# A change to a kernel

A Trainium2 kernel in Tile. Each change is traced through the code before it is run; then its result is given, and at the end why.

## The inputs

From the reference program:

~~~python
D_MODEL = 1024
BATCH = 1
SEQ = 1024
DEPTH = 2
CHUNK = 64
N_MIXERS = 2
EPS = 1e-6
RET_HEADS = 4
RET_QK_DIM = D_MODEL // RET_HEADS
RET_V_DIM = 2 * D_MODEL // RET_HEADS
RET_QK_WIDTH = RET_HEADS * RET_QK_DIM
RET_WIDTH = RET_HEADS * RET_V_DIM
ROPE_BASE = 10000.0
ATT_HEADS = 16
ATT_HEAD_DIM = 2 * D_MODEL // ATT_HEADS
ATT_WIDTH = ATT_HEADS * ATT_HEAD_DIM
LEFT_CHUNKS = 8
BAND = (LEFT_CHUNKS + 1) * CHUNK
MAX_REL = 2 * CHUNK
N_RET_LAYERS = (DEPTH + 1) // 2
N_ATT_LAYERS = DEPTH // 2
DEPTH_2 = 1
POOL_WINDOWS = (2, 4, 8, 16)
POOL_WIDTH = D_MODEL // 2
POOL_GROUP = POOL_WIDTH // len(POOL_WINDOWS)
N_HEADS = 8
QK_NOPE = 64
QK_ROPE = 32
QK_HEAD = QK_NOPE + QK_ROPE
V_HEAD = 64
ATTN_WIDTH = N_HEADS * V_HEAD
Q_LORA = D_MODEL // 4
KV_LORA = D_MODEL // 8
MIX_WIDTH = POOL_WIDTH + ATTN_WIDTH
IN_SPLITS = (POOL_WIDTH, POOL_WIDTH, Q_LORA, KV_LORA, QK_ROPE, ATTN_WIDTH)
IN_WIDTH = sum(IN_SPLITS)
ROPE_THETA = 10000.0
Q_BLOCK = 128
def setup_inputs(seed=0):
    out = dict(first_inputs(seed))
    for name, value in second_inputs(seed + 1).items():
        if name != "x":
            out[name + "_2"] = value
    return out
def setup_inputs(seed=0):
    import zlib
    import numpy as np
    out = dict(_drawn_inputs(seed))
    spreads = {}
    factors = {'att_q_g': 8.0,
     'att_k_g': 8.0,
     'att_rel_bias': 2.772,
     'ada_b_2': 6.256,
     'norm_g_2': 6.959,
     'pool_scale_2': 8.0,
     'g_q_lat_2': 8.0,
     'w_uq_2': 5.587,
     'g_kv_lat_2': 8.0,
     'g_qnorm_2': 8.0,
     'g_knorm_2': 8.0}
    for name, (base, spread) in spreads.items():
        noise = np.random.default_rng([zlib.crc32(name.encode()), seed]).standard_normal(out[name].shape)
        drawn = base * np.exp(spread * noise) if base else spread * noise
        out[name] = __import__('jax').numpy.asarray(drawn.astype(out[name].dtype))
    for name, factor in factors.items():
        out[name] = (out[name] * factor).astype(out[name].dtype)
    return out
~~~

## The kernel

This version passes the check below. Parts that the changes do not touch are left out, as marked.

~~~python
import itertools
import math
from contextlib import ExitStack
import numpy as np
import concourse.bass as bass
import concourse.tile as tile
from concourse import mybir
from concourse.masks import make_identity
from concourse._compat import with_exitstack
F32 = mybir.dt.float32
F32R = mybir.dt.float32r
I32 = mybir.dt.int32
# ... lines 13 to 15 left out
DRAM = bass.MemoryType.DRAM
PSUM = bass.MemoryType.PSUM
P = 128
S = 1024
D = 1024
NT = S // P
# ... lines 22 to 30 left out
def _split_const(v, bits, n):
    parts = []
    for _ in range(n - 1):
        e = math.floor(math.log2(abs(v)))
        q = 2.0 ** (e - bits + 1)
        part = math.floor(v / q) * q
        parts.append(part)
        v -= part
    parts.append(float(np.float32(v)))
    return parts
PI_PARTS = _split_const(TWO_PI, 8, 4)
def _shape_consts():
# ... lines 43 to 55 stand in the diff
    edge = np.ones((4, 16), np.float32)
    for gi, w in enumerate((2, 4, 8, 16)):
        for t in range(8):
            lo, hi = max(t - w // 2, 0), t + (w - w // 2)
            edge[gi, t] = w / (hi - lo)
            tt = S - 8 + t
            lo, hi = tt - w // 2, min(tt + (w - w // 2), S)
            edge[gi, 8 + t] = w / (hi - lo)
    return {"k_dec": dec, "k_inv0": inv0, "k_inv2": inv2, "k_edge": edge.reshape(1, 64)}
_CONSTS = _shape_consts()
GAMMA = [1.0 - 2.0 ** (-5.0 - h) for h in range(4)]
@with_exitstack
def trio_kernel(ctx: ExitStack, tc: tile.TileContext, a: dict, out: bass.AP):
    nc = tc.nc
    uid = [0]
    def nm(s):
        uid[0] += 1
        return f"{s}_{uid[0]}"
    hp = ctx.enter_context(tc.tile_pool(name="hp", bufs=16))
    gp = ctx.enter_context(tc.tile_pool(name="gp", bufs=1))
    pst = {}
    dp = ctx.enter_context(tc.tile_pool(name="dp", bufs=1, space=DRAM))
    PS_MAIN = {"pj": 3, "ot": 1, "b1": 2, "b2": 1}
    PS_ATT = {"ot": 1, "b1": 3, "b2": 2}
    def open_psum(cfg):
        g = tc.tile_pool(name=nm("ps"), bufs=1, space=PSUM, reuse_waits="tile")
# ... lines 82 to 84 left out
    def bank(tag="pj"):
        return pst["ps"].tile([P, 512], F32, tag=tag, name=nm(tag), bufs=pst["cfg"][tag])
    def bank2():
        return pst["ps"].tile([P, 2, 512], F32, tag="b2", name=nm("b2"), bufs=pst["cfg"]["b2"])
    open_psum(PS_MAIN)
    def f5(cols=512):
        return gp.tile([P, 512], F32, tag="f5", name=nm("f5"), bufs=6)[:, :cols]
# ... lines 92 to 98 stand in the diff
    nc.vector.memset(ones, 1.0)
    nhalf = col(8, "nhalf")
    nc.vector.memset(nhalf, -0.5)
    halfpi = col(1, "halfpi")
    nc.vector.memset(halfpi, math.pi / 2)
    def tt(eng, o, i0, i1, op):
        eng.tensor_tensor(o, i0, i1, op=op)
    def sub_lo(eng, lo, src, hi):
        return eng.tensor_tensor(lo, src, hi.bitcast(F32), op=ALU.subtract)
    def rows_to_cols(dst, dram_rows, n, raw=False):
        r = gp.tile([32, P], F32, tag="rows", name=nm("rows"), bufs=2)
        nc.sync.dma_start(r[:n], dram_rows)
        ps = bank("b1")
        nc.tensor.transpose(ps[:, :n], r[:n, :], ident[:n, :n])
        nc.vector.tensor_copy(dst, ps[:, :n])
    def rstd_of(dst, ssq, inv_n, n):
        t = small(8)
        nc.gpsimd.tensor_scalar(t[:, :n], ssq, inv_n, EPS, op0=ALU.mult, op1=ALU.add)
        nc.gpsimd.tensor_tensor(dst, t[:, :n], nhalf[:, :n], op=ALU.pow)
    def stage(shape):
        return gp.tile(shape, F32, tag="wst", name=nm("wst"), bufs=2)
    def w_tile(shape):
        return (gp.tile(shape, F32R, tag="whi", name=nm("whi"), bufs=4),
                gp.tile(shape, F32R, tag="wlo", name=nm("wlo"), bufs=4))
    def split_w(st, shape, eng=None):
# ... lines 124 to 127 left out
    def load_w(src):
        for k0 in range(0, KB, 4):
            st = stage([P, 4, 256])
# ... lines 131 to 141 left out
        for _ in g:
            pass
    def merge(ga, ta, gb, tb, rest=False):
        done_a = done_b = 0.0
        while True:
            first = done_a / ta <= done_b / tb
            c = next(ga if first else gb, None)
            if c is None:
                if not rest:
                    drain(gb if first else ga)
                return
            if first:
                done_a += c
            else:
                done_b += c
# ... lines 157 to 159 left out
    def proj_t(hT, src, done):
        bg_slot()
        wt = list(load_w(src))
        for half in range(2):
            tk = slice(half * 512, half * 512 + 512)
            ps = [bank() for _ in range(2)]
            for k0, (hi, lo) in wt:
                for cb in range(2):
                    cs = slice(cb * P, cb * P + P)
# ... lines 169 to 175 left out
    def proj_n(hT, src, done):
        bg_slot()
        wt = list(load_w(src))
        for th in range(2):
            ps = [bank().rearrange("p (t c) -> p t c", t=2) for _ in range(2)]
            for k0, (hi, lo) in wt:
                for t4 in range(4):
                    t = 4 * th + t4
                    tk = slice(t * P, t * P + P)
                    o = ps[t4 // 2][:, t4 % 2, :]
# ... lines 186 to 191 left out
                    yield 0.65
                    if k0 == KB - 2 and t % 2 == 1:
                        done(2 * th + t4 // 2, ps[t4 // 2])
    def silu_cols(c_ap, name):
        cc = col(8, name)
        rows_to_cols(cc, c_ap.rearrange("o (k p) -> (o k) p", p=P), 8)
        th = small(8)
        nc.scalar.activation(th, cc, AF.Tanh, scale=0.5)
        cs = col(8, name + "s")
        nc.vector.scalar_tensor_tensor(cs, th, 1.0, cc, op0=ALU.add, op1=ALU.mult)
# ... lines 202 to 208 stand in the diff
            (eng or nc.sync).dma_start(st, src[:, 2 * k2:2 * k2 + 2, c0:c0 + 512])
            for i in range(2):
                k = 2 * k2 + i
                if k == 0:
                    nc.vector.tensor_scalar(acc, st[:, 0, :], cs[:, 0:1], None, op0=ALU.mult)
                else:
                    nc.vector.scalar_tensor_tensor(acc, st[:, i, :], cs[:, k:k + 1], acc, op0=ALU.mult, op1=ALU.add)
        br = (alloc() if alloc else gp.tile([P, 2, 512], F32, tag="ast", name=nm("ast"), bufs=1))[0:1, 0, :]
        nc.sync.dma_start(br, b[:, c0:c0 + 512])
        nc.vector.tensor_tensor(acc[0:1, :], acc[0:1, :], br, op=ALU.add)
        return acc
    def ada_cols(acc):
        ps = bank("b1")
        for i in range(4):
            nc.tensor.matmul(ps[:, i:i + 1], acc[:, i * P:i * P + P], ones[:, 0:1], start=True, stop=True)
        return ps
    mods = {}
    def ada_prep(l, c_ap, g_ap):
        mods[l] = dict(cs=silu_cols(c_ap, f"c{l}"), A=col(8, f"A{l}"), B=col(8, f"B{l}"), ng=col(8, f"ng{l}"))
        rows_to_cols(mods[l]["ng"], g_ap.rearrange("o (k p) -> (o k) p", p=P), 8)
    def ada_col_steps(l, w, b, alloc=None, eng=None):
        m = mods[l]
        for c in range(2):
            sl = slice(4 * c, 4 * c + 4)
            acc = ada_chunk(m["cs"], w, b, 1024 + 512 * c, alloc, eng)
# ... lines 234 to 236 left out
            acc = ada_chunk(m["cs"], w, b, 512 * c, alloc, eng)
# ... lines 238 to 240 left out
    def ada_gate_steps(l, w, b, gscale=1.0):
        g = gp.tile([P, D], F32, tag="gate", name=nm("gate"))
        mods[l]["gate"] = g
        for c in range(2):
            acc = ada_chunk(mods[l]["cs"], w, b, 2048 + 512 * c)
# ... lines 246 to 267 left out
    def norm_pair(pool, l, hT, xts, tp):
        m = mods[l]
        xns = []
        ssq = small(8)
# ... lines 272 to 275 left out
        rs = small(8)
# ... lines 277 to 293 left out
    def load_wout(src, nk, c, colscale, alloc, wt, eng=None):
        cs = slice(512 * c, 512 * c + 512)
        for kp in range(nk // 2):
            st = stage([P, 2, 512])
            nc.sync.dma_start(st, src[:, 2 * kp:2 * kp + 2, cs])
            for i in range(2):
                k = 2 * kp + i
                hi, lo = alloc(k)
                if colscale is None:
                    nc.scalar.copy(hi, st[:, i, :])
                    sub_lo(eng or nc.vector, lo, st[:, i, :], hi)
                else:
                    sc = colscale[:, k:k + 1]
                    nc.scalar.activation(hi, st[:, i, :], AF.Copy, scale=sc)
                    nc.vector.scalar_tensor_tensor(lo, st[:, i, :], sc, hi.bitcast(F32),
                                                   op0=ALU.mult, op1=ALU.subtract)
                wt.append((hi, lo))
            yield 1.0
# ... lines 312 to 314 left out
    def split_y(y, yf, n):
        nc.scalar.copy(y[:, 0], yf)
        sub_lo(nc.gpsimd if n % 2 else nc.vector, y[:, 1], yf, y[:, 0])
    def f5y():
        return f5().rearrange("p (k c) -> p k c", k=4)
# ... lines 320 to 328 stand in the diff
                nc.tensor.matmul(ps, y[:, 0, i, :], hi, start=(k == 0), stop=False)
                nc.tensor.matmul(ps, y[:, 0, i, :], lo, start=False, stop=False)
                nc.tensor.matmul(ps, y[:, 1, i, :], hi, start=False, stop=(k == nk - 1))
                if i % 2:
                    yield 1.3
        done(t, ps)
    def out_first(l, w_out, nk, ys, x_src, x_dst, colscale, env):
        wt = []
        drain(load_wout(w_out.rearrange("(k p) n -> p k n", p=P), nk, 0, colscale, hp_page, wt))
        def done(t, ps):
            rows = slice(t * P, t * P + P)
            tmp = f5()
            nc.vector.tensor_tensor(tmp, ps, mods[l]["gate"][:, 0:512], op=ALU.mult)
            xo = f5()
            nc.sync.dma_start(xo, x_src[rows, 0:512])
            nc.vector.tensor_tensor(xo, xo, tmp, op=ALU.add)
            nc.scalar.dma_start(x_dst[rows, 0:512], xo)
        for t in range(NT):
            yield from out_rows(nk, wt, ys, lambda: env["yt"](), t, done)
    def out_second(l, w_out, nk, ys, x_src, x_dst, colscale, nxt, first, env):
        cs = slice(512, 1024)
        with tc.tile_pool(name=nm("po"), bufs=1, reuse_waits="tile") as po:
            def alloc(k):
                if k < 4:
# ... lines 353 to 360 stand in the diff
            hT = alloc_hT() if nxt is not None else None
            xts = {}
            def done(t, ps):
                rows = slice(t * P, t * P + P)
                tmp = f5()
                nc.vector.tensor_tensor(tmp, ps, mods[l]["gate"][:, cs], op=ALU.mult)
                if nxt is None:
                    xo = f5()
                    nc.sync.dma_start(xo, x_src[rows, cs])
                    nc.vector.tensor_tensor(xo, xo, tmp, op=ALU.add)
                    nc.scalar.dma_start(x_dst[rows, cs], xo)
                    return
                xt = po.tile([P, D], F32, tag="xt", name=nm("xt"), bufs=2)
                nc.sync.dma_start(xt[:, :512], x_dst[rows, :512])
                nc.sync.dma_start(xt[:, 512:], x_src[rows, cs])
                nc.vector.tensor_tensor(xt[:, 512:], xt[:, 512:], tmp, op=ALU.add)
                nc.scalar.dma_start(x_dst[rows, cs], xt[:, 512:])
                xts[t] = xt
                if t % 2 == 1:
                    norm_pair(po, nxt, hT, [xts[t - 1], xts[t]], t // 2)
            for t in range(NT):
                drain(out_rows(nk, wt, ys, env["yt"], t, done))
        return hT
    def trig(ang, cos, sin, k):
        for _ in range(2):
# ... lines 386 to 389 left out
        nc.vector.tensor_scalar(ang, ang, 3.1415925, -3.1415925, op0=ALU.min, op1=ALU.max)
        nc.scalar.activation(sin, ang, AF.Sin)
        nc.scalar.activation(k, ang, AF.Abs)
# ... lines 393 to 399 stand in the diff
    hT = alloc_hT()
    with tc.tile_pool(name="l0", bufs=1, reuse_waits="tile") as lp:
        cosT = lp.tile([P, S], F32, tag="cs", name="cosT", bufs=2)
        sinT = lp.tile([P, S], F32, tag="cs", name="sinT", bufs=2)
        sg_st = [dp.tile([S, 512], F32, name=f"sg0_{h}") for h in range(4)]
        def qk_tile(dt=F32R):
            return lp.tile([P, S], dt, tag="qk", name=nm("qk"), bufs=8)
        x_tiles = []
        for t in range(NT):
            xt = qk_tile(F32)
            nc.scalar.dma_start(xt, x0[t * P:t * P + P, :])
            x_tiles.append(xt)
        m = mods[0]
        ab = lp.tile([P, 16], F32, tag="ab", name="ab")
        rows_to_cols(ab, a["ada_b"][0:1, 0:2048].rearrange("o (k p) -> (o k) p", p=P), 16)
        nc.vector.tensor_scalar(ab[:, 8:16], ab[:, 8:16], 1.0, None, op0=ALU.add)
# ... lines 416 to 422 stand in the diff
                    st = lp.tile([P, 2, 512], F32, tag="v", name=nm("ada0"), bufs=8)
                    nc.sync.dma_start(st, src[:, 2 * k2:2 * k2 + 2, c0:c0 + 512])
                    for i in range(2):
                        k = 2 * k2 + i
                        if k == 0:
                            nc.vector.tensor_scalar(acc, st[:, 0, :], m["cs"][:, 0:1], None, op0=ALU.mult)
                        else:
                            nc.vector.scalar_tensor_tensor(acc, st[:, i, :], m["cs"][:, k:k + 1], acc,
                                                           op0=ALU.mult, op1=ALU.add)
                ps = ada_cols(acc)
# ... lines 433 to 438 left out
        for tp in range(NT // 2):
            xns = x_tiles[2 * tp:2 * tp + 2]
            ssq = small(8)
            for i, xt in enumerate(xns):
                for j in range(2):
                    jk = f5()
                    nc.scalar.activation(jk, xt[:, 512 * j:512 * j + 512], AF.Square,
                                         accum_out=ssq[:, 2 * i + j:2 * i + j + 1])
# ... lines 447 to 450 left out
            rs = small(8)
# ... lines 452 to 454 left out
        def turn_x(k, q4, ps):
# ... lines 456 to 461 left out
            else:
                nc.scalar.activation(tmp, ps, AF.Identity, scale=A, bias=B)
            tk = slice(512 * q4, 512 * q4 + 512)
            nc.scalar.copy(hT[k][0][:, tk], tmp)
            return sub_lo(nc.vector if q4 or k % 2 else nc.gpsimd, hT[k][1][:, tk], tmp, hT[k][0][:, tk])
        for k in range(4):
            for q4 in range(2):
                turn_x(k, q4, bank("b1"))
        w = a["ret_w_in"][0]
        ada_prep(1, a["c"], a["norm_g"][1:2])
        bg.append(ada_col_steps(1, a["ada_w"][1], a["ada_b"][1:2]))
        bg.append(ada_gate_steps(0, a["ada_w"][0], a["ada_b"][0:1]))
        def gate_proj(h):
            for c in range(2):
                def done(tp, ps, c=c):
                    th = f5().rearrange("p (t c) -> p t c", t=2)
                    nc.scalar.activation(th, ps, AF.Tanh, scale=0.5)
                    nc.vector.scalar_tensor_tensor(th, th, 1.0, ps, op0=ALU.add, op1=ALU.mult)
                    nc.sync.dma_start(
                        sg_st[h][256 * tp:256 * tp + 256, 256 * c:256 * c + 256].rearrange("(t p) c -> p t c", p=P), th)
                yield from proj_n(hT, wcols(w, 4096 + 512 * h + 256 * c), done)
# ... lines 483 to 492 stand in the diff
                    tt(nc.vector, t4, p2, cosT[:, tk], ALU.mult)
                    tt(nc.vector, t1, t1, t2, ALU.subtract)
                    tt(nc.vector, t3, t3, t4, ALU.add)
                    for (hi, lo), src in zip(tl, (t1, t3)):
                        nc.scalar.copy(hi[:, tk], src)
                        sub_lo(nc.gpsimd, lo[:, tk], src, hi[:, tk])
                yield from proj_t(hT, wcols(w, base + 256 * h), done)
                res.append(tl)
            vt = [(lp.tile([P, 2, 512], F32R, tag="v", name=nm("vh"), bufs=8),
                   lp.tile([P, 2, 512], F32R, tag="v", name=nm("vl"), bufs=8)) for _ in range(4)]
            for c in range(2):
                cs = slice(256 * c, 256 * c + 256)
                def done(tp, ps, cs=cs):
                    nc.scalar.copy(vt[tp][0][:, :, cs], ps)
                    sub_lo(nc.vector, vt[tp][1][:, :, cs], ps, vt[tp][0][:, :, cs])
# ... lines 508 to 516 stand in the diff
                ps = bank("b1")[:, :256]
                for b, (kt, qt) in enumerate(((kk1, q1), (kk2, q2))):
                    nc.tensor.matmul(ps, kt[0][:, js], qt[0][:, qs], start=(b == 0), stop=False)
# ... lines 520 to 537 stand in the diff
                    isl = slice(P * i, P * i + P)
                    last = j == 2 * p + i
                    nc.tensor.matmul(o[:, i, :], sT[:, 0, isl], vh[:, j % 2, :], start=(j == 0), stop=False)
                    nc.tensor.matmul(o[:, i, :], sT[:, 0, isl], vl[:, j % 2, :], start=False, stop=False)
# ... lines 542 to 552 stand in the diff
                    sg = f5()
                    nc.sync.dma_start(sg, sg_st[h][t * P:t * P + P, :])
                    nc.vector.scalar_tensor_tensor(sg, o[:, i, :], rs[:, i:i + 1], sg, op0=ALU.mult, op1=ALU.mult)
                    res_.append((t, sg))
                return res_
            def store(t, sg):
# ... lines 559 to 568 stand in the diff
                if n < len(seq):
                    p, j = seq[n]
                    live[p, j] = score(p, j)
# ... lines 572 to 579 stand in the diff
                    if pend:
                        store(*pend.pop(0))
                        yield 0.45
                    if j == 2 * p + 1:
                        pend += norm(p, outs[p])
            for x_ in pend:
                store(*x_)
                yield 0.45
        def gate_done(h, c):
            def done(tp, ps):
                th = f5().rearrange("p (t c) -> p t c", t=2)
                nc.scalar.activation(th, ps, AF.Tanh, scale=0.5)
                nc.vector.scalar_tensor_tensor(th, th, 1.0, ps, op0=ALU.add, op1=ALU.mult)
                nc.sync.dma_start(
                    sg_st[h][256 * tp:256 * tp + 256, 256 * c:256 * c + 256].rearrange("(t p) c -> p t c", p=P), th)
            return done
        def first_gate():
            wt = load_w(wcols(w, 4096))
            ps = [bank().rearrange("p (t c) -> p t c", t=2) for _ in range(3)]
            ps.append(bank("ot").rearrange("p (t c) -> p t c", t=2))
            for kp in range(2):
# ... lines 601 to 603 left out
                else:
                    for k in range(4, 8):
                        for q4 in range(2):
                            last = turn_x(k, q4, bank("b1"))
                for tp in range(4):
                    for k0, (hi, lo) in w2:
                        for i in range(2):
                            tk = slice((2 * tp + i) * P, (2 * tp + i) * P + P)
# ... lines 612 to 626 left out
        posi = lp.tile([P, S], I32, tag="v", name="posi", bufs=8)
        nc.sync.dma_start(posi, a["positions"].partition_broadcast(P))
        ang = lp.tile([P, S], F32, tag="v", name="ang", bufs=8)
        kk = lp.tile([P, S], F32, tag="v", name="kk", bufs=8)
# ... lines 631 to 639 stand in the diff
        pc2 = col(8, "pc2")
        nc.vector.tensor_copy(pc2, ps[:, :8])
        inv2 = col(16, "inv2")
        nc.sync.dma_start(inv2, a["k_inv2"].partition_broadcast(P))
        ang2 = f5(128).rearrange("p (t c) -> p t c", t=NT)
        k2 = f5(128).rearrange("p (t c) -> p t c", t=NT)
        nc.vector.tensor_tensor(ang2, pc2.unsqueeze(2).to_broadcast([P, NT, 16]),
                                inv2.unsqueeze(1).to_broadcast([P, NT, 16]), op=ALU.mult)
# ... lines 648 to 650 left out
        rows_to_cols(gn, a["ret_gn_g"].rearrange("o (k p) -> (o k) p", p=P), 16)
        nc.vector.tensor_scalar(gn, gn, 0.5, None, op0=ALU.mult)
        res = []
        drain(qkv_proj(0, res))
# ... lines 655 to 670 stand in the diff
    hT = out_second(*po_args, 1, first, env)
    w = a["att_w_in"][0]
    rbd = dp.tile([16, P, 768], F32, name="rbd")
    rb1 = dp.tile([16, 768], F32, name="rb1")
    with tc.tile_pool(name="l1", bufs=1, reuse_waits="tile") as lp:
# ... lines 676 to 684 left out
        rows = gp.tile([32, P], F32, tag="rows", name=nm("rows"), bufs=2)
        nc.sync.dma_start(rows[0:1], a["att_q_g"])
        nc.sync.dma_start(rows[1:2], a["att_k_g"])
        ps = bank("b1")
        nc.tensor.transpose(ps[:, :2], rows[:2], ident[:2, :2])
# ... lines 690 to 696 left out
        def head_proj(h, res):
            hc = slice(h * P, h * P + P)
            tl = [(lp.tile([P, S], F32R, tag="qk", name=nm("qk"), bufs=8),
                   lp.tile([P, S], F32R, tag="qk", name=nm("qk"), bufs=8)) for _ in range(2)]
            def done_qk(tp, ps):
                ssq = small(8)
# ... lines 703 to 707 left out
                rs = small(8)
# ... lines 709 to 731 left out
            vh = lp.tile([P, NT, P], F32R, tag="v", name=nm("vh"), bufs=4)
            vl = lp.tile([P, NT, P], F32R, tag="v", name=nm("vl"), bufs=4)
            sgt = lp.tile([P, S], F32, tag="sg", name=nm("sg"), bufs=2)
# ... lines 735 to 765 left out
        def attention(h, res):
# ... lines 767 to 774 left out
            def score(t):
                j0 = max(0, t - 4)
                n_k = (t + 1 - j0) * P
                ts_ = slice(t * P, t * P + P)
# ... lines 779 to 786 left out
                st = lp.tile([P, 640], F32, tag="s", name=nm("s"), bufs=4)
# ... lines 788 to 803 left out
            def turn(p, g):
                js = keys(p)
                pp = bank("b1").rearrange("p (j t c) -> p j t c", j=2, t=2)
                for u in range(2):
                    j = js[2 * g + u]
                    for i in range(2):
                        st, j0 = probs[2 * p + i]
                        if j0 <= j <= 2 * p + i:
                            nc.tensor.transpose(pp[:, u, i, :], st[:, (j - j0) * P:(j - j0) * P + P], ident)
                        else:
                            nc.vector.memset(pp[:, u, i, :], 0.0)
                pT = lp.tile([P, 2, 2, 256], F32R, tag="pT", name=nm("pT"), bufs=3)
                ppf = pp.rearrange("p j t c -> p j (t c)")
                nc.scalar.copy(pT[:, 0], ppf)
                sub_lo(nc.vector, pT[:, 1], ppf, pT[:, 0])
                tr[p, g] = pT
            def value(p, g):
                js = keys(p)
                if g == 0:
                    acc_o[p] = bank("ot")[:, :256]
                ot, pT = acc_o[p], tr.pop((p, g))
                for u in range(2):
                    j = js[2 * g + u]
                    first, last = j == js[0], j == js[-1]
                    nc.tensor.matmul(ot, vh[:, j, :], pT[:, 0, u, :], start=first, stop=False)
# ... lines 829 to 838 stand in the diff
                if o_[0] == "S":
                    score(int(o_[1]))
                    yield 0.8
                elif o_[0] == "T":
                    turn(int(o_[1]), int(o_[2]))
                    yield 0.45
                else:
                    value(int(o_[1]), int(o_[2]))
                    yield 0.65
        res = []
        drain(head_proj(0, res))
        for h in range(16):
            if h < 14:
                nres = []
                merge(attention(h, res), 16.5, head_proj(h + 1, nres), 44.5)
                res = nres
            elif h == 14:
                nres = []
                att = attention(h, res)
                merge(att, 9.0, head_proj(h + 1, nres), 44.5, rest=True)
# ... lines 859 to 865 stand in the diff
                att = attention(h, res)
                merge(att, 16.5, first, 16.5, rest=True)
                drain(att)
    hT = out_second(*po_args, 2, first, env)
    w = a["w_in_2"][0]
    sg2d = dp.tile([512, S], F32, name="sg2d")
    with tc.tile_pool(name="l2", bufs=1, reuse_waits="tile") as lp:
        glat = col(3, "glat")
        rows = gp.tile([32, P], F32, tag="rows", name=nm("rows"), bufs=2)
        nc.sync.dma_start(rows[0:2], a["g_q_lat_2"].rearrange("o (k p) -> (o k) p", p=P))
        nc.sync.dma_start(rows[2:3], a["g_kv_lat_2"])
        ps = bank("b1")
        nc.tensor.transpose(ps[:, :3], rows[:3], ident[:3, :3])
# ... lines 879 to 892 stand in the diff
        nc.tensor.transpose(ps[:96, :2], grow, ident[:2, :2])
        gc2 = col(2, "gc2")
        nc.vector.tensor_copy(gc2[:96], ps[:96, :2])
# ... lines 896 to 898 left out
        def gain_tab(name, tab, which, c0):
            g_ = lp.tile([P, NT, 16], F32, tag=name, name=name)
            nc.vector.tensor_tensor(g_, tab, gqk[:, which, c0:c0 + 16].unsqueeze(1).to_broadcast([P, NT, 16]),
# ... lines 902 to 905 left out
        latT = [(lp.tile([P, S], F32R, tag="lat", name=nm("lat"), bufs=6),
                 lp.tile([P, S], F32R, tag="lat", name=nm("lat"), bufs=6)) for _ in range(3)]
        kr = lp.tile([P, NT, 32], F32, tag="kr", name="kr")
        kss = lp.tile([P, NT], F32, tag="kss", name="kss")
        for part, c0 in enumerate((1024, 1280)):
            def done(tp, ps, part=part):
                tk = slice(256 * tp, 256 * tp + 256)
                ssq = small(8)
                jk = f5()
                wd = 256 if part == 0 else 128
                for i in range(2):
                    nc.scalar.activation(jk[:, :wd], ps[:, i, :wd], AF.Square, accum_out=ssq[:, i:i + 1])
                    if part == 1:
                        t = 2 * tp + i
                        nc.scalar.activation(jk[:, 128:160], ps[:, i, 128:160], AF.Square, accum_out=kss[:, t:t + 1])
                rs = small(8)
                rstd_of(rs[:, :2], ssq[:, :2], 1.0 / wd, 2)
                ln = f5().rearrange("p (t c) -> p t c", t=2)
                for i in range(2):
                    nc.vector.tensor_scalar(ln[:, i, :wd], ps[:, i, :wd], rs[:, i:i + 1], None, op0=ALU.mult)
                if part == 1:
                    nc.vector.tensor_copy(kr[:, 2 * tp:2 * tp + 2, :], ps[:, :, 128:160])
                pt = bank("b1").rearrange("p (b t c) -> p b t c", b=2, t=2)
                for b in range(wd // P):
                    for i in range(2):
                        nc.tensor.transpose(pt[:, b, i, :], ln[:, i, b * P:b * P + P], ident)
                for b in range(wd // P):
                    hi, lo = latT[2 * part + b]
                    sc = glat[:, 2 * part + b:2 * part + b + 1]
                    src = pt[:, b].rearrange("p t c -> p (t c)")
                    nc.scalar.activation(hi[:, tk], src, AF.Copy, scale=sc)
                    nc.vector.scalar_tensor_tensor(lo[:, tk], src, sc, hi[:, tk].bitcast(F32),
                                                   op0=ALU.mult, op1=ALU.subtract)
            drain(proj_n(hT, wcols(w, c0), done))
# ... lines 940 to 951 left out
        def second_stage(g):
            st = stage([P, 2, 384])
# ... lines 954 to 957 left out
            st = stage([P, 512])
# ... lines 959 to 969 left out
                o = lp.tile([96, 2, 4, P], F32R, tag="t2", name=nm("t2"), bufs=3)
# ... lines 971 to 978 left out
            for t in range(NT):
# ... lines 980 to 999 left out
                ssq = small(8)
# ... lines 1001 to 1005 left out
                rs = small(8)
# ... lines 1007 to 1035 left out
        def gate_attn(c):
            def done(half, pg):
                for cb in range(2):
                    ps = pg[cb]
                    th = f5()
                    nc.scalar.activation(th, ps, AF.Tanh, scale=0.5)
                    nc.vector.scalar_tensor_tensor(th, th, 1.0, ps, op0=ALU.add, op1=ALU.mult)
                    r0 = 256 * c + 128 * cb
                    nc.sync.dma_start(sg2d[r0:r0 + P, 512 * half:512 * half + 512], th)
            yield from proj_t(hT, wcols(w, 1440 + 256 * c), done)
        merge(chain(gate_attn(0), gate_attn(1)), 41.5, chain(second_stage(0), second_stage(1)), 40.0)
        for c in range(2):
# ... lines 1048 to 1053 left out
            def done(half, pu, us=us):
                for cb in range(2):
                    nc.scalar.copy(us[cb][:, 8 + 512 * half:8 + 512 * half + 512], pu[cb])
            drain(proj_t(hT, wcols(w, 256 * c), done))
# ... lines 1058 to 1093 left out
            def done(half, pg, c=c, pooled=pooled):
                tk = slice(512 * half, 512 * half + 512)
                for cb in range(2):
                    gi = 2 * c + cb
                    ps = pg[cb]
                    th = f5()
                    nc.scalar.activation(th, ps, AF.Tanh, scale=0.5)
                    nc.vector.scalar_tensor_tensor(th, th, 1.0, ps, op0=ALU.add, op1=ALU.mult)
                    nc.gpsimd.tensor_tensor(th, th, pooled[cb][:, tk], op=ALU.mult)
                    for i in range(4):
                        nc.sync.dma_start(ys[2][4 * half + i][:, gi, :], th[:, P * i:P * i + P])
            drain(proj_t(hT, wcols(w, 512 + 256 * c), done))
# ... lines 1106 to 1108 left out
        def load_head(h):
            g, hh = divmod(h, 4)
            qk = []
# ... lines 1112 to 1121 left out
            sg = lp.tile([64, S], F32, tag="qkv", name=nm("sg"), bufs=2)
# ... lines 1123 to 1149 left out
        def turn(n, j2):
            pp = bank("b1").rearrange("p (j t c) -> p j t c", j=2, t=2)
# ... lines 1152 to 1160 left out
        def value(n, j2):
            h, p = divmod(n, 4)
            _, vv, sg = heads[h]
# ... lines 1164 to 1179 left out
            yf = f5(256)
# ... lines 1181 to 1217 left out
        def final_rows():
# ... lines 1219 to 1221 left out
            def loads(t):
# ... lines 1223 to 1225 left out
                yf = stage([P, 8, P])
                chained(yf[:, 0:n_k, :], ys[2][t][:, 0:n_k, :])
                for k4 in range(2):
                    y.append(lp.tile([P, 2, 4, P], F32R, tag=("v", "t2")[k4], name=nm("yt"), bufs=(2, 3)[k4]))
# ... lines 1230 to 1236 left out
            for t in range(NT):
                y, yf, xo, whole = nxt
# ... lines 1239 to 1244 left out
                for c, k in order:
# ... lines 1246 to 1256 left out
                    if k == 7:
                        cs = slice(512 * c, 512 * c + 512)
# ... lines 1259 to 1272 left out
        merge(att, 180.0, chain((10.0 for _ in range(5)), w0), 60.0)
# ... lines 1274 to 1302 left out
~~~

## The check

Each version is built for the chip and then run in the instruction-level simulator with its race detector on. The run must end, and the outputs must be finite and agree with the reference within bounds. A version can fail by a data race, a semaphore race, a deadlock, NaN or inf, wrong values, a read of memory that it has not written, or a refusal by the build. The simulator fills memory that was never written with NaN and refuses most reads of bytes that still belong to an earlier tile. Tile gives a tile its slot at its first write; tiles of one tag take their slots in the order in which the code first writes them, while other ready work may be reordered; a deadlock over slots is found when the kernel is built.

## Change 1, to the kernel above

~~~diff
--- before.py
+++ after.py
@@ -43,13 +43,13 @@
     gam = 1.0 - 2.0 ** (-5.0 - np.arange(4, dtype=np.float64))
     j = np.arange(P)[:, None]
     i = np.arange(P)[None, :]
-    dec = np.zeros((4, P, 3, P), np.float32)
+    dec = np.zeros((4, P, 2 * P + 8), np.float32)
     for h in range(4):
-        for d in range(3):
-            m = gam[h] ** np.abs(P * d + i - j)
-            if d == 0:
-                m = m * ((j // 64) <= (i // 64))
-            dec[h, :, d, :] = m / 16.0
+        dec[h, :, :P] = gam[h] ** (np.abs(i - j) - i) * ((j // 64) <= (i // 64)) / 16.0
+        dec[h, :, P:2 * P] = gam[h] ** (0 * i - j) / 16.0
+        for t in range(4):
+            dec[h, :, 2 * P + t] = gam[h] ** (512 - P * t - np.arange(P)) / 16.0
+            dec[h, :, 2 * P + 4 + t] = gam[h] ** (P * t + np.arange(P))
     f0 = np.power(10000.0, np.arange(0, 256, 2) / 256).astype(np.float32)
     inv0 = (np.float32(1.0) / f0).astype(np.float32).reshape(P, 1)
     inv2 = np.power(10000.0, -np.arange(0, 32, 2) / 32).astype(np.float32).reshape(1, 16)
@@ -92,7 +92,7 @@
     def col(n, name):
         return gp.tile([P, n], F32, tag=name, name=nm(name))
     def small(n, tag="sml"):
-        return gp.tile([P, n], F32, tag=tag, name=nm(tag), bufs=8)
+        return gp.tile([P, n], F32, tag=tag, name=nm(tag), bufs=8 if tag == "sml" else 6)
     ident = gp.tile([P, P], F32, tag="ident", name="ident")
     make_identity(nc, ident)
     ones = gp.tile([P, P], F32, tag="ones", name="ones")
@@ -202,7 +202,7 @@
         nc.vector.tensor_scalar(cs, cs, 0.5, None, op0=ALU.mult)
         return cs
     def ada_chunk(cs, w, b, c0, alloc=None, eng=None):
-        acc = gp.tile([P, 512], F32, tag="acc", name=nm("acc"), bufs=2)
+        acc = gp.tile([P, 512], F32, tag="acc", name=nm("acc"), bufs=1)
         src = w.rearrange("(k p) n -> p k n", p=P)
         for k2 in range(4):
             st = alloc() if alloc else gp.tile([P, 2, 512], F32, tag="ast", name=nm("ast"), bufs=1)
@@ -320,9 +320,8 @@
     def out_rows(nk, wt, ys, ytile, t, done):
         ps = bank()
         for k4 in range(nk // 4):
-            yf, y = ytile()
-            nc.sync.dma_start(yf, ys[t][:, 4 * k4:4 * k4 + 4, :])
-            split_y(y, yf, k4)
+            y = ytile()
+            nc.sync.dma_start(y.bitcast(F32), ys[t][:, :, 4 * k4:4 * k4 + 4, :])
             for i in range(4):
                 k = 4 * k4 + i
                 hi, lo = wt[k]
@@ -353,8 +352,7 @@
                     return w_tile([P, 512])
                 t = po.tile([P, 2, 512], F32R, tag="ow", name=nm("ow"), bufs=12)
                 return t[:, 0, :], t[:, 1, :]
-            env["yt"] = lambda: (po.tile([P, 4, P], F32, tag="yf", name=nm("yf"), bufs=4),
-                                 po.tile([P, 2, 4, P], F32R, tag="yt", name=nm("yt"), bufs=4))
+            env["yt"] = lambda: po.tile([P, 2, 4, P], F32R, tag="yt", name=nm("yt"), bufs=6)
             wt = []
             load = load_wout(w_out.rearrange("(k p) n -> p k n", p=P), nk, 1, colscale, alloc, wt)
             merge(first, env["left"], load, float(nk // 2))
@@ -393,7 +391,7 @@
         nc.scalar.activation(cos, k, AF.Sin, scale=-1.0, bias=halfpi[:, 0:1])
     x0 = a["x"][0]
     xs = [dp.tile([S, D], F32, name=f"xs{i}") for i in range(2)]
-    ys = [[dp.tile([P, nk, P], F32, name=f"ys{l}_{t}") for t in range(NT)] for l, nk in enumerate((16, 16, 8))]
+    ys = [[dp.tile([P, 2, 16, P] if l < 2 else [P, 8, P], F32, name=f"ys{l}_{t}") for t in range(NT)] for l in range(3)]
     ada_prep(0, a["c"], a["norm_g"][0:1])
     cos2 = gp.tile([P, NT, 16], F32, tag="cos2", name="cos2")
     sin2 = gp.tile([P, NT, 16], F32, tag="sin2", name="sin2")
@@ -416,7 +414,7 @@
         def ada_part(c):
             sl = slice(4 * c, 4 * c + 4)
             for c0 in (1024, 0):
-                acc = gp.tile([P, 512], F32, tag="acc", name=nm("acc"), bufs=2)
+                acc = lp.tile([P, 512], F32, tag="sT", name=nm("acc"), bufs=4)
                 src = a["ada_w"][0].rearrange("(k p) n -> p k n", p=P)
                 c0 += 512 * c
                 for k2 in range(4):
@@ -483,10 +481,14 @@
         def qkv_proj(h, res):
             for base in (0, 1024):
                 tl = [(qk_tile(), qk_tile()) for _ in range(2)]
-                def done(half, pp):
+                if base:
+                    raw = lp.tile([P, 2, 512], F32, tag="st", name=nm("raw"), bufs=2)
+                    res.append(raw)
+                def done(half, pp, base=base):
                     tk = slice(512 * half, 512 * half + 512)
                     p1, p2 = pp
-                    t1, t2, t3, t4 = f5(), f5(), f5(), f5()
+                    t1, t3 = (raw[:, 0, :], raw[:, 1, :]) if base and not half else (f5(), f5())
+                    t2, t4 = f5(), f5()
                     tt(nc.vector, t1, p1, cosT[:, tk], ALU.mult)
                     tt(nc.vector, t3, p1, sinT[:, tk], ALU.mult)
                     tt(nc.vector, t2, p2, sinT[:, tk], ALU.mult)
@@ -508,9 +510,26 @@
                 yield from proj_n(hT, wcols(w, 2048 + 512 * h + 256 * c), done)
             res.append(vt)
         def retention(h, res):
-            dec = lp.tile([P, 3, P], F32, tag="dec", name=nm("dec"))
+            dec = lp.tile([P, 2 * P + 8], F32, tag="dec", name=nm("dec"))
             nc.sync.dma_start(dec, a["k_dec"][h])
-            (q1, q2), (kk1, kk2), vt = res
+            (q1, q2), raw, (kk1, kk2), vt = res
+            def turn_k(j):
+                ps = bank("b1")
+                for b in range(2):
+                    nc.tensor.transpose(ps[:, b * P:b * P + P], raw[:, b, j * P:j * P + P], ident)
+                kT = lp.tile([P, 2, 256], F32R, tag="sT", name=nm("kT"), bufs=4)
+                sc = dec[:, 2 * P + j:2 * P + j + 1]
+                nc.scalar.activation(kT[:, 0, :], ps[:, :256], AF.Copy, scale=sc)
+                nc.vector.scalar_tensor_tensor(kT[:, 1, :], ps[:, :256], sc, kT[:, 0, :].bitcast(F32),
+                                               op0=ALU.mult, op1=ALU.subtract)
+                return kT
+            def grow_state(j, kT, o):
+                vh, vl = vt[j // 2]
+                for b in range(2):
+                    bs = slice(P * b, P * b + P)
+                    nc.tensor.matmul(o[:, b, :], kT[:, 0, bs], vh[:, j % 2, :], start=(j == 0), stop=False)
+                    nc.tensor.matmul(o[:, b, :], kT[:, 0, bs], vl[:, j % 2, :], start=False, stop=False)
+                    nc.tensor.matmul(o[:, b, :], kT[:, 1, bs], vh[:, j % 2, :], start=False, stop=(j == 3))
             def score(p, j):
                 qs = slice(256 * p, 256 * p + 256)
                 js = slice(P * j, P * j + P)
@@ -520,18 +539,25 @@
                     nc.tensor.matmul(ps, kt[0][:, js], qt[1][:, qs], start=False, stop=False)
                     nc.tensor.matmul(ps, kt[1][:, js], qt[0][:, qs], start=False, stop=(b == 1))
                 i0 = 1 if j == 2 * p + 1 else 0
+                sT = lp.tile([P, 2, 256], F32R, tag="sT", name=nm("sT"), bufs=4)
+                st = f5(256)
+                f = GAMMA[h] ** (-P * (j % 4))
                 cs = slice(P * i0, 256)
-                st = f5(256)
-                d0 = 2 * p + i0 - j
-                f = 1.0 if d0 < 2 else GAMMA[h] ** (P * (d0 - 1))
-                d1 = min(d0, 1)
-                nc.vector.scalar_tensor_tensor(st[:, cs], ps[:, cs], f,
-                                               dec[:, d1:d1 + 2 - i0, :].rearrange("p a b -> p (a b)"),
-                                               op0=ALU.mult, op1=ALU.mult)
-                sT = lp.tile([P, 2, 256], F32R, tag="sT", name=nm("sT"), bufs=4)
+                if 2 * p <= j:
+                    nc.vector.scalar_tensor_tensor(st[:, cs], ps[:, cs], f, dec[:, :256 - P * i0],
+                                                   op0=ALU.mult, op1=ALU.mult)
+                else:
+                    nc.vector.tensor_scalar(st, ps, dec[:, P:P + 1], f, op0=ALU.mult, op1=ALU.mult)
                 nc.scalar.copy(sT[:, 0, cs], st[:, cs])
                 sub_lo(nc.gpsimd, sT[:, 1, cs], st[:, cs], sT[:, 0, cs])
                 return sT, i0
+            def inter(p, o, sth, stl):
+                for i in range(2):
+                    ts_ = slice(256 * p + P * i, 256 * p + P * i + P)
+                    for b, qt in enumerate((q1, q2)):
+                        nc.tensor.matmul(o[:, i, :], qt[0][:, ts_], sth[:, b, :], start=(b == 0), stop=False)
+                        nc.tensor.matmul(o[:, i, :], qt[0][:, ts_], stl[:, b, :], start=False, stop=False)
+                        nc.tensor.matmul(o[:, i, :], qt[1][:, ts_], sth[:, b, :], start=False, stop=False)
             def value(p, j, sT, i0, o):
                 vh, vl = vt[j // 2]
                 for i in range(i0, 2):
@@ -542,11 +568,15 @@
                     nc.tensor.matmul(o[:, i, :], sT[:, 1, isl], vh[:, j % 2, :], start=False, stop=last)
             def norm(p, o):
                 ssq = small(8)
+                out_dec = dec[:, 2 * P + 4 + 2 * (p % 2):2 * P + 6 + 2 * (p % 2)]
                 for i in range(2):
                     jk = f5()
                     nc.scalar.activation(jk, o[:, i, :], AF.Square, accum_out=ssq[:, i:i + 1])
                 rs = small(8)
+                for _ in range(2):
+                    nc.gpsimd.tensor_tensor(ssq[:, :2], ssq[:, :2], out_dec, op=ALU.mult)
                 rstd_of(rs[:, :2], ssq[:, :2], 1.0 / 512, 2)
+                nc.gpsimd.tensor_tensor(rs[:, :2], rs[:, :2], out_dec, op=ALU.mult)
                 res_ = []
                 for i in range(2):
                     t = 2 * p + i
@@ -559,10 +589,26 @@
                 ps = bank("ot")
                 for b in range(4):
                     nc.tensor.transpose(ps[:, b * P:b * P + P], sg[:, b * P:b * P + P], ident)
-                yo = lp.tile([P, 4, P], F32, tag="yo", name=nm("yo"), bufs=2)
-                nc.scalar.copy(yo.rearrange("p k c -> p (k c)"), ps)
-                (nc.scalar if h == 3 else nc.sync).dma_start(ys[0][t][:, 4 * h:4 * h + 4, :], yo)
-            seq = [(p, j) for p in range(4) for j in range(2 * p + 2)]
+                yo = lp.tile([P, 2, 512], F32R, tag="yo", name=nm("yo"), bufs=1)
+                nc.scalar.copy(yo[:, 0, :], ps)
+                sub_lo(nc.vector, yo[:, 1, :], ps, yo[:, 0, :])
+                (nc.scalar if h == 3 else nc.sync).dma_start(
+                    ys[0][t][:, :, 4 * h:4 * h + 4, :],
+                    yo.bitcast(F32).rearrange("p a (k c) -> p a k c", k=4))
+            kTs = []
+            for j in range(4):
+                kTs.append(turn_k(j))
+                yield 0.25
+            state = bank2()
+            for j in range(4):
+                grow_state(j, kTs[j], state)
+                yield 1.3
+            sth = lp.tile([P, 2, 512], F32R, tag="st", name=nm("sth"), bufs=2)
+            stl = lp.tile([P, 2, 512], F32R, tag="st", name=nm("stl"), bufs=2)
+            for b in range(2):
+                nc.scalar.copy(sth[:, b, :], state[:, b, :])
+                sub_lo(nc.vector, stl[:, b, :], state[:, b, :], sth[:, b, :])
+            seq = [(p, j) for p in range(4) for j in range(p // 2 * 4, 2 * p + 2)]
             live, outs, pend = {}, {}, []
             lag = 2
             for n in range(len(seq) + lag):
@@ -572,8 +618,11 @@
                     yield 0.65
                 if n >= lag:
                     p, j = seq[n - lag]
-                    if j == 0:
+                    if j % 4 == 0:
                         outs[p] = bank2()
+                        if p > 1:
+                            inter(p, outs[p], sth, stl)
+                            yield 2.6
                     sT, i0 = live.pop((p, j))
                     value(p, j, sT, i0, outs[p])
                     yield 1.3 if i0 == 0 else 0.65
@@ -631,9 +680,9 @@
         nc.vector.tensor_copy(ang, posi)
         nc.vector.tensor_scalar(ang, ang, inv0[:, 0:1], None, op0=ALU.mult)
         trig(ang, cosT, sinT, kk)
-        pi2 = lp.tile([8, P], I32, tag="pi2", name="pi2")
+        pi2 = lp.tile([8, P], I32, tag="v", name="pi2", bufs=8)
         nc.sync.dma_start(pi2, a["positions_2"].rearrange("o (t p) -> (o t) p", p=P))
-        pf2 = lp.tile([8, P], F32, tag="pf2", name="pf2")
+        pf2 = lp.tile([8, P], F32, tag="v", name="pf2", bufs=8)
         nc.vector.tensor_copy(pf2, pi2)
         ps = bank("b1")
         nc.tensor.transpose(ps[:, :8], pf2, ident[:8, :8])
@@ -655,16 +704,16 @@
         for h in range(4):
             if h < 3:
                 nres = []
-                merge(retention(h, res), 36.0, gate_proj(h + 1), 41.5)
+                merge(retention(h, res), 32.0, gate_proj(h + 1), 41.5)
                 drain(qkv_proj(h + 1, nres))
                 res = nres
             else:
                 bg_flush()
-                env = {"left": 50.0, "yt": lambda: (f5y(), lp.tile([P, 2, 4, P], F32R, tag="cs", name=nm("yt"), bufs=2))}
+                env = {"left": 50.0, "yt": lambda: lp.tile([P, 2, 4, P], F32R, tag="cs", name=nm("yt"), bufs=2)}
                 po_args = (0, a["ret_w_out"][0], 16, ys[0], x0, xs[0], gn)
                 first = out_first(*po_args, env)
                 ret = retention(h, res)
-                for _ in range(6):
+                for _ in range(14):
                     next(ret)
                 merge(ret, 32.0, first, 32.0, rest=True)
                 drain(ret)
@@ -829,10 +878,13 @@
                     nc.tensor.matmul(ot, vh[:, j, :], pT[:, 1, u, :], start=False, stop=False)
                     nc.tensor.matmul(ot, vl[:, j, :], pT[:, 0, u, :], start=False, stop=last)
                 if 2 * g + 2 == len(js):
-                    yf = lp.tile([P, 256], F32, tag="yo", name=nm("yo"), bufs=3)
+                    yf = f5(256)
                     nc.vector.tensor_tensor(yf, ot, sgt[:, 256 * p:256 * p + 256], op=ALU.mult)
+                    yo = lp.tile([P, 2, 256], F32R, tag="yo", name=nm("yo"), bufs=2)
+                    nc.scalar.copy(yo[:, 0, :], yf)
+                    sub_lo(nc.gpsimd, yo[:, 1, :], yf, yo[:, 0, :])
                     for i in range(2):
-                        nc.sync.dma_start(ys[1][2 * p + i][:, h, :], yf[:, P * i:P * i + P])
+                        (nc.scalar if h > 13 else nc.sync).dma_start(ys[1][2 * p + i][:, :, h, :], yo[:, :, P * i:P * i + P].bitcast(F32))
             order = ("S0 S1 S2 T00 S3 V00 T10 S4 T11 V10 S5 V11 T20 S6 T21 V20 S7 T22 V21 V22 "
                      "T30 T31 V30 T32 V31 V32").split()
             for o_ in order:
@@ -859,7 +911,7 @@
                 res = nres
             else:
                 bg_flush()
-                env = {"left": 60.0, "yt": lambda: (f5y(), lp.tile([P, 2, 4, P], F32R, tag="qk", name=nm("yt"), bufs=8))}
+                env = {"left": 60.0, "yt": lambda: lp.tile([P, 2, 4, P], F32R, tag="qk", name=nm("yt"), bufs=8)}
                 po_args = (1, a["att_w_out"][0], 16, ys[1], xs[0], xs[1], None)
                 first = out_first(*po_args, env)
                 drain(att)
@@ -879,14 +931,14 @@
         nc.vector.tensor_copy(glat, ps[:, :3])
         psc = col(4, "psc")
         rows_to_cols(psc, a["pool_scale_2"].rearrange("o (k p) -> (o k) p", p=P), 4)
-        gqk = gp.tile([P, 2, 96], F32, tag="gqk", name="gqk")
+        gqk = lp.tile([P, 2, 96], F32, tag="gqk", name="gqk")
         nc.sync.dma_start(gqk[:, 0, :], a["g_qnorm_2"].partition_broadcast(P))
         nc.sync.dma_start(gqk[:, 1, :], a["g_knorm_2"].partition_broadcast(P))
-        edge = gp.tile([P, 64], F32, tag="edge", name="edge")
+        edge = lp.tile([P, 64], F32, tag="edge", name="edge")
         nc.sync.dma_start(edge, a["k_edge"].partition_broadcast(P))
         bg.append(ada_gate_steps(2, a["ada_w_2"][0], a["ada_b_2"], 0.5))
         sc2 = 96.0 ** -0.5
-        grow = gp.tile([2, 96], F32, tag="grow", name="grow")
+        grow = lp.tile([2, 96], F32, tag="grow", name="grow")
         nc.sync.dma_start(grow[0:1], a["g_qnorm_2"])
         nc.sync.dma_start(grow[1:2], a["g_knorm_2"])
         ps = bank("b1")
~~~

### Trace

**Step 1. The hunks.**
- `_shape_consts`: `dec` becomes [4, 128, 264]. Columns 0:128 are the diagonal, 128:256 are gam^(-j), 256:260 key factors, 260:264 row factors.
- `small`: tags other than `sml` fall to 6 slots. gp `acc` falls to 1.
- `out_rows`: loads hi and lo by one DMA into an F32R tile. po drops `yf` and gives `yt` 6 slots.
- `ys[0]`, `ys[1]` become [P, 2, 16, P]; `ys[2]` stays [P, 8, P].
- Layer 0: `acc` moves to tag `sT`, `raw` is added (tag `st`, 2 slots), with `turn_k`, `grow_state` and `inter`. The score factors, `norm` and `store` change; so do `seq`, bank2 use, the `pi2`/`pf2` tags and the count of `next(ret)`.
- Layer 1: `yf` comes from f5, `yo` is split. Layer 2: `gqk`, `edge`, `grow` move to lp.

**Step 2. Is the decay algebra exact?** Let B = 512·(p//2), and let a query be B + 128t + i. Each output row is now held divided by gam^(128t+i).
- Earlier key tile in the same half: the true power is 128(t−j%4)+i−jj, so the division leaves −128(j%4)−jj. The code gives `f = GAMMA[h] ** (-P * (j % 4))` times column 128, gam^(−jj)/16. Equal.
- Diagonal, j=2p: columns 0:128 carry |i−j|−i with the mask, columns 128:256 carry gam^(−jj), and the operand is `dec[:, :256]`. Equal.
- j=2p+1: i0=1, ps columns 128:256 against `dec[:, :128]`, the diagonal. Equal.
- p=3, j=4: `2 * p <= j` is false, so the scalar form covers all 256 columns with f=1. Right.

**Step 3. The state across halves.** For p=2,3 the remaining keys are tiles 0..3. The key factor is gam^(512−128t−jj)/16, and with the row factor it gives gam^(512+128t+i−key)/16. `turn_k` transposes `raw[:, b, jP:jP+P]` from [d, token] to [token, d]. `grow_state` contracts tokens to give [d, v], and `inter` contracts d with `qt[..][:, ts_]`. Both halves b appear in all three products. Range: gam(0)^(−511) is about 1e7, its square 1e14, and gam^512 about 9e-8. Nothing overflows fp32.

**Step 4. Norm.** Two in-place products give ssq·dec², the old ssq, before `rstd_of` adds EPS; then rs·dec restores the row scale. `out_dec` for p=0..3 takes 260:262, 262:264, 260:262, 262:264, which is t=0,1 / 2,3 / 0,1 / 2,3. All operands are SBUF [P,2], legal on GpSimd, and each core reads only its own partitions.

**Step 5. Does `value` wipe what `inter` put down?** Its flag is `start=(j == 0)`. For p=2 and 3, j begins at 4, so no value matmul starts a group. `inter` starts at `b == 0` once per i, and o[:, 0] and o[:, 1] are 2 KiB each, separate banks. For p=0,1, j=0 starts. `if j % 4 == 0` fires at (0,0), (1,0), (2,4), (3,4), once per p. `grow_state` has start at j=0 and stop at j=3. By the Trainium skill's PSUM page, a start clears one bank in the quadrants it writes, so no open group is harmed.

**Step 6. `raw`: is it written in full and unpacked rightly?** `base and not half` is true for base 1024, half 0. t1 and t3 are then raw[:,0,:] and raw[:,1,:], 512 tokens each, and the in-place subtract and add finish them. `turn_k` reads tokens up to 511. `res` holds q, raw, k, vt, matching `(q1, q2), raw, (kk1, kk2), vt = res`. For base 0, `raw` is not evaluated.

**Step 7. Slots.**
- `st`, 2: raw0, sth0, then stl0 in raw0's place once the four `turn_k` calls have read it. raw1 waits for `inter(3)`, which is emitted before `qkv_proj(1)`, since `merge` without `rest` drains retention.
- `sT`, 4: four kT fill it; score (0,0) needs kT0, freed by `grow_state(0)`, emitted earlier. In `seq` three are live at most.
- `b2`, 1: `state` is freed by the copies to sth and stl, emitted before outs[0]; norm(p) precedes outs[p+1].
- `v`: posi, ang, kk, pi2, pf2 are five of 8.
- `yo`, 1: each store releases by its DMA.

f5: `pend` holds two `sg` across the longer inter step; other users release without it. No cycle.

**Step 8. `acc` with one slot.** `ada_chunk` is a plain function, and in `ada_col_steps` each acc is renamed by the next chunk. The consuming lines and the `bg` runner are left out. The lines using the tags of `small` other than `sml` are also left out, so these two reductions are not proven.

**Step 9. Does `out_first` read rows of `ys[0]` before head 3 writes them?** The new prologue has 4 + 4 yields, then the old six, so `range(14)` stops after value (0,1) as before. From there, costs accumulate: store(0) follows 1.95, store(1) follows 4.35, store(2) follows 12.6, store(3) 14.35, store(4) 19.35. `first` reaches k4=3 of row 0 only after 7.8, row 1 after 18.2, row 2 after 28.6. Retention ends at 25.05 and `rest=True` returns with `first` near 25. Each store is emitted before its read; the DRAM tile dependency gives the wait.

**Step 10. Layout through DRAM.** Store: `yo.bitcast(F32)` is viewed as [P,2,4,128] into `ys[0][t][:, :, 4h:4h+4, :]`. Load: [P,2,4,128] at 4·k4, then y[:,0,i] and y[:,1,i]. Layer 1 writes [P,2,128] at [:, :, h, :] from `yo[:, :, P*i:P*i+P]`. The index orders agree. The final layer keeps `ys[2][t][:, 0:n_k, :]` with the old shape.

**Step 11. Operand legality of that route.** Both sides of each DMA are F32 after the bitcast, so no cast is asked of an HWDGE queue; the skill's DMA page says a float32r destination would cast. The bits were rounded when yo was written as F32R. Whether the builder accepts a float32r matmul operand whose last writer is a DMA seen as F32 is not stated by the Trainium skill. In `store`, `sub_lo(nc.vector, ...)` has one PSUM input and one SBUF input, which is legal; the layer 1 split on GpSimd reads SBUF only.

**Step 12. Space.** Layer 0 adds 8192 bytes for `st`. It loses 480 (dec), 1024 (pi2, pf2), 2048 (acc) and 1408 (gqk, edge, grow), for at most 3232 net, less whatever the `small` cut saves. The total cannot be formed. Layer 1 `yo` goes from 3·1024 to 2·2048. po: −8 KiB +8 KiB.

**Step 13. Weighing.** No printed line shows a fault. The riskiest new access is the state path, closed by `start=(b == 0)` in `inter` with value never starting at j≥4. What remains is unproven: the builder's view of the bitcast load, the space, and the reduced slots in hidden lines. The forecast is a pass, with a build refusal as the main alternative.

Verdict before the run: it passes the check (chance of passing: 77 in 100).

### Result

The version passed the check.

## Why change 1 passed

A near version produced NaN or inf:

~~~text
NonfiniteError: ys0_0_79 has 131072 nan elements, 100%
~~~

From that version to this one:

~~~diff
--- before.py
+++ after.py
@@ -551,7 +551,4 @@
                 nc.scalar.copy(sT[:, 0, cs], st[:, cs])
                 sub_lo(nc.gpsimd, sT[:, 1, cs], st[:, cs], sT[:, 0, cs])
-                if p == 0:
-                    d_ = dp.tile([P, 256 - P * i0], F32, name=nm("dbgst"))
-                    nc.sync.dma_start(d_, st[:, cs])
                 return sT, i0
             def inter(p, o, sth, stl):
@@ -580,9 +577,5 @@
                     nc.gpsimd.tensor_tensor(ssq[:, :2], ssq[:, :2], out_dec, op=ALU.mult)
                 rstd_of(rs[:, :2], ssq[:, :2], 1.0 / 512, 2)
-                d_ = dp.tile([P, 2], F32, name=nm("dbgss"))
-                nc.sync.dma_start(d_, ssq[:, :2])
                 nc.gpsimd.tensor_tensor(rs[:, :2], rs[:, :2], out_dec, op=ALU.mult)
-                d_ = dp.tile([P, 2], F32, name=nm("dbgrs"))
-                nc.sync.dma_start(d_, rs[:, :2])
                 res_ = []
                 for i in range(2):
@@ -591,11 +584,7 @@
                     nc.sync.dma_start(sg, sg_st[h][t * P:t * P + P, :])
                     nc.vector.scalar_tensor_tensor(sg, o[:, i, :], rs[:, i:i + 1], sg, op0=ALU.mult, op1=ALU.mult)
-                    d_ = dp.tile([P, 512], F32, name=nm("dbgsg"))
-                    nc.sync.dma_start(d_, sg)
                     res_.append((t, sg))
                 return res_
             def store(t, sg):
-                d_ = dp.tile([P, 512], F32, name=nm("dbgsgb"))
-                nc.sync.dma_start(d_, sg)
                 ps = bank("ot")
                 for b in range(4):
@@ -604,6 +593,4 @@
                 nc.scalar.copy(yo[:, 0, :], ps)
                 sub_lo(nc.vector, yo[:, 1, :], ps, yo[:, 0, :])
-                d_ = dp.tile([P, 2, 512], F32, name=f"dbgyo{h}_{t}_")
-                nc.sync.dma_start(d_, yo.bitcast(F32))
                 (nc.scalar if h == 3 else nc.sync).dma_start(
                     ys[0][t][:, :, 4 * h:4 * h + 4, :],
@@ -727,5 +714,5 @@
                 first = out_first(*po_args, env)
                 ret = retention(h, res)
-                for _ in range(6):
+                for _ in range(14):
                     next(ret)
                 merge(ret, 32.0, first, 32.0, rest=True)
~~~

The easiest place to break is the last head of layer 0, where `first` (`out_first`) loads `ys[0][t]` while retention still produces head 3's part. Tile orders a DRAM read only behind writes emitted earlier. The new prologue adds four `yield 0.25` and four `yield 1.3` steps, so `for _ in range(14):` still stops after value (0,1).

From there store(0) is emitted once retention has counted 1.95, and store(1) once it has counted 4.35. Row 0's `4 * k4:4 * k4 + 4` load with k4 = 3 comes only after 7.8 on the `first` side.

With `range(6)`, the six steps cover four `turn_k` and two `grow_state`. Store(0) then follows 1.3 + 1.3 + 0.65·3 + 1.3 + 0.65 + 0.65 + 0.65 + 1.3 = 9.1. `merge` resumes `first` at 7.8 against 9.1, so the k4 = 3 load is emitted before the store.

The message fits. `ys0_0_79` is row tile 0 of `ys[0]`, and 131072 = 128·2·4·128 is exactly one k4 load, 100% NaN, hence never written. Heads 0 to 2 had filled the other three. The message gives no k4 index, but only head 3's part can be unwritten, since each earlier retention was drained before this merge. The deciding rule comes from the code's emission order and the check's NaN fill.

On a chip. No chip run of this version is shown, and a pass in the simulator leaves that open.

The trace in hindsight. Step 9 decided it: it recounted the 14 steps and the costs 1.95, 4.35, 12.6, 14.35, 19.35 and 25.05 against row reads at 7.8, 18.2 and 28.6. All of these recount correctly. 

Step 13 ranked the state path as riskiest, while the near run broke at step 9's place. The pass settles step 11's doubt about the builder accepting the bitcast load, step 12's space, and step 8's reduced slots, which rested on left-out lines.

To carry over. When steps are added to a generator that is advanced by a fixed count before a merge, recount that count and compare, for the first rows, when each DRAM store is emitted with when the other generator's load of it is emitted.
